# Sum of squares for the first RMS norm gathered on the vector engine, with the semaphore counts of both norm phases rewritten

A Trainium2 kernel in raw Bass, reviewed for correctness before it was run.

## The reference

~~~python
import jax, jax.numpy as jnp
from jax import lax
import numpy as np
D_MODEL = 2048
BATCH = 1
SEQ = 1024
DEPTH = 2
DEC_BATCH = 8
DEC_SEQ = 8
PAST_LEN = 2048
PAGE_SIZE = 128
N_A_LAYERS = DEPTH // 2
N_B_LAYERS = DEPTH - N_A_LAYERS
D_CONV = D_MODEL
CONV_WIDTH = 31
HEAD_DIM = 64
N_HEADS = D_MODEL // HEAD_DIM
N_KV_HEADS = max(N_HEADS // 8, 1)
GROUP = N_HEADS // N_KV_HEADS
Q_WIDTH = N_HEADS * HEAD_DIM
KV_WIDTH = N_KV_HEADS * HEAD_DIM
WINDOW = 128
ATTN_BLOCK = WINDOW
RMS_EPS = 1e-6
LN_EPS = 1e-5
kernel_name = 'conformer_swa_sink_yoco_step'
def rms_norm(x, g):
    xf = x.astype(jnp.float32)
    y = xf * lax.rsqrt(jnp.mean(xf * xf, axis=-1, keepdims=True) + RMS_EPS)
    return (y * g.astype(jnp.float32)).astype(x.dtype)
def layer_norm(x, g, b):
    xf = x.astype(jnp.float32)
    mu = jnp.mean(xf, axis=-1, keepdims=True)
    xc = xf - mu
    var = jnp.mean(xc * xc, axis=-1, keepdims=True)
    y = xc * lax.rsqrt(var + LN_EPS) * g.astype(jnp.float32) + b.astype(jnp.float32)
    return y.astype(x.dtype)
def conv_mixer(u, buf, w_in, conv_w, conv_b, ln_g, ln_b, w_out):
    z = u @ w_in
    a, b, gate = jnp.split(z, 3, axis=-1)
    c = a * jax.nn.sigmoid(b)
    full = jnp.concatenate([buf.astype(c.dtype), c], axis=1)
    y = lax.conv_general_dilated(
        full, conv_w[:, None, :].astype(c.dtype), window_strides=(1,), padding='VALID',
        dimension_numbers=('NWC', 'WIO', 'NWC'), feature_group_count=D_CONV)
    y = y + conv_b
    y = jax.nn.silu(layer_norm(y, ln_g, ln_b))
    out = (y * jax.nn.silu(gate)) @ w_out
    return out, full[:, -(CONV_WIDTH - 1):]
def sink_softmax(s, mask, sink):
    s = jnp.where(mask, s, -jnp.inf)
    m = jnp.maximum(jnp.max(s, axis=-1, keepdims=True), sink)
    p = jnp.exp(s - m)
    return p / (jnp.sum(p, axis=-1, keepdims=True) + jnp.exp(sink - m))
def swa_prompt(q, k, v, sinks):
    n, t = q.shape[:2]
    nb = t // ATTN_BLOCK
    qb = q.reshape(n, nb, ATTN_BLOCK, N_KV_HEADS, GROUP, HEAD_DIM)
    def band(x):
        xb = x.reshape(n, nb, ATTN_BLOCK, N_KV_HEADS, HEAD_DIM)
        prev = jnp.pad(xb, ((0, 0), (1, 0), (0, 0), (0, 0), (0, 0)))[:, :-1]
        return jnp.concatenate([prev, xb], axis=2)
    kb, vb = band(k), band(v)
    s = jnp.einsum('bnqkgd,bnjkd->bnkgqj', qb, kb,
                   preferred_element_type=jnp.float32) * (HEAD_DIM ** -0.5)
    blk = jnp.arange(nb)[:, None, None]
    qpos = blk * ATTN_BLOCK + jnp.arange(ATTN_BLOCK)[None, :, None]
    kpos = (blk - 1) * ATTN_BLOCK + jnp.arange(2 * ATTN_BLOCK)[None, None, :]
    diff = qpos - kpos
    mask = ((diff >= 0) & (diff < WINDOW) & (kpos >= 0))[None, :, None, None]
    p = sink_softmax(s, mask, sinks.astype(jnp.float32).reshape(N_KV_HEADS, GROUP, 1, 1))
    o = jnp.einsum('bnkgqj,bnjkd->bnqkgd', p.astype(v.dtype), vb)
    return o.reshape(n, t, Q_WIDTH)
def swa_sample(q, k_all, v_all, qpos, kpos, sinks):
    n, t = q.shape[:2]
    qg = q.reshape(n, t, N_KV_HEADS, GROUP, HEAD_DIM)
    s = jnp.einsum('bqkgd,bjkd->bkgqj', qg, k_all,
                   preferred_element_type=jnp.float32) * (HEAD_DIM ** -0.5)
    diff = qpos[:, None] - kpos[None, :]
    mask = ((diff >= 0) & (diff < WINDOW) & (kpos[None, :] >= 0))[None, None, None]
    p = sink_softmax(s, mask, sinks.astype(jnp.float32).reshape(N_KV_HEADS, GROUP, 1, 1))
    o = jnp.einsum('bkgqj,bjkd->bqkgd', p.astype(v_all.dtype), v_all)
    return o.reshape(n, t, Q_WIDTH)
def trunk(x, conv_state, cache_k, cache_v, past_len, norm_pre, norm_post, w_in_a, conv_w,
          conv_b, ln_g, ln_b, w_out_a, kv_norm, w_kv, w_in_b, sinks, w_out_b):
    n, t = x.shape[:2]
    h = x
    new_conv = []
    new_k = new_v = None
    attend = None
    for layer in range(DEPTH):
        u = rms_norm(h, norm_pre[layer])
        if layer < N_A_LAYERS:
            o, buf = conv_mixer(u, conv_state[layer], w_in_a[layer], conv_w[layer], conv_b[layer],
                                ln_g[layer], ln_b[layer], w_out_a[layer])
            new_conv.append(buf)
        else:
            if layer == N_A_LAYERS:
                kv = rms_norm(h, kv_norm) @ w_kv
                k, v = jnp.split(kv, 2, axis=-1)
                k = k.reshape(n, t, N_KV_HEADS, HEAD_DIM)
                v = v.reshape(n, t, N_KV_HEADS, HEAD_DIM)
                if cache_k is None:
                    keep = min(WINDOW, t)
                    new_k, new_v = k[:, -keep:], v[:, -keep:]
                    attend = lambda q, sk, k=k, v=v: swa_prompt(q, k, v, sk)
                else:
                    w_buf = cache_k.shape[1]
                    k_all = jnp.concatenate([cache_k.astype(k.dtype), k], axis=1)
                    v_all = jnp.concatenate([cache_v.astype(v.dtype), v], axis=1)
                    kpos = jnp.concatenate([past_len - w_buf + jnp.arange(w_buf),
                                            past_len + jnp.arange(t)])
                    qpos = past_len + jnp.arange(t)
                    new_k, new_v = k_all[:, -w_buf:], v_all[:, -w_buf:]
                    attend = lambda q, sk, k_all=k_all, v_all=v_all, qpos=qpos, kpos=kpos: \
                        swa_sample(q, k_all, v_all, qpos, kpos, sk)
            j = layer - N_A_LAYERS
            z = u @ w_in_b[j]
            q, gate = jnp.split(z, 2, axis=-1)
            q = q.reshape(n, t, N_HEADS, HEAD_DIM)
            o = (attend(q, sinks[j]) * jax.nn.silu(gate)) @ w_out_b[j]
        h = h + rms_norm(o, norm_post[layer])
    return h, jnp.stack(new_conv), new_k, new_v
def setup_inputs(seed: int = 0) -> dict:
    key = jax.random.key(seed)
    ks = jax.random.split(key, 20)
    f32 = jnp.float32
    w_buf = min(WINDOW, PAST_LEN)
    nrm = lambda k, shape, scale: jax.random.normal(k, shape, f32) * scale
    return {
        'x_prompt': nrm(ks[0], (BATCH, SEQ, D_MODEL), 1.0),
        'x_sample': nrm(ks[1], (DEC_BATCH, DEC_SEQ, D_MODEL), 1.0),
        'state_conv': nrm(ks[2], (N_A_LAYERS, DEC_BATCH, CONV_WIDTH - 1, D_CONV), 0.5),
        'cache_k': nrm(ks[3], (DEC_BATCH, w_buf, N_KV_HEADS, HEAD_DIM), 1.0),
        'cache_v': nrm(ks[4], (DEC_BATCH, w_buf, N_KV_HEADS, HEAD_DIM), 1.0),
        'norm_pre': 1.0 + nrm(ks[5], (DEPTH, D_MODEL), 0.05),
        'norm_post': 1.0 + nrm(ks[6], (DEPTH, D_MODEL), 0.05),
        'w_in_a': nrm(ks[7], (N_A_LAYERS, D_MODEL, 3 * D_CONV), D_MODEL ** -0.5),
        'conv_w': nrm(ks[8], (N_A_LAYERS, CONV_WIDTH, D_CONV), CONV_WIDTH ** -0.5),
        'conv_b': nrm(ks[9], (N_A_LAYERS, D_CONV), 0.02),
        'ln_g': 1.0 + nrm(ks[10], (N_A_LAYERS, D_CONV), 0.05),
        'ln_b': nrm(ks[11], (N_A_LAYERS, D_CONV), 0.02),
        'w_out_a': nrm(ks[12], (N_A_LAYERS, D_CONV, D_MODEL), D_CONV ** -0.5),
        'kv_norm': 1.0 + nrm(ks[13], (D_MODEL,), 0.05),
        'w_kv': nrm(ks[14], (D_MODEL, 2 * KV_WIDTH), D_MODEL ** -0.5),
        'w_in_b': nrm(ks[15], (N_B_LAYERS, D_MODEL, 2 * Q_WIDTH), D_MODEL ** -0.5),
        'sinks': nrm(ks[16], (N_B_LAYERS, N_HEADS), 1.0),
        'w_out_b': nrm(ks[17], (N_B_LAYERS, Q_WIDTH, D_MODEL), Q_WIDTH ** -0.5),
    }
def reference(x_prompt, x_sample, state_conv, cache_k, cache_v, norm_pre, norm_post, w_in_a,
              conv_w, conv_b, ln_g, ln_b, w_out_a, kv_norm, w_kv, w_in_b, sinks, w_out_b):
    conv0 = jnp.zeros((N_A_LAYERS, x_prompt.shape[0], CONV_WIDTH - 1, D_CONV), x_prompt.dtype)
    y_prompt, state_conv_prompt, cache_k_prompt, cache_v_prompt = trunk(
        x_prompt, conv0, None, None, 0, norm_pre, norm_post, w_in_a, conv_w, conv_b, ln_g, ln_b,
        w_out_a, kv_norm, w_kv, w_in_b, sinks, w_out_b)
    y_sample, state_conv_sample, cache_k_sample, cache_v_sample = trunk(
        x_sample, state_conv, cache_k, cache_v, PAST_LEN, norm_pre, norm_post, w_in_a, conv_w,
        conv_b, ln_g, ln_b, w_out_a, kv_norm, w_kv, w_in_b, sinks, w_out_b)
    return (y_prompt, y_sample, state_conv_prompt, cache_k_prompt, cache_v_prompt,
            state_conv_sample, cache_k_sample, cache_v_sample)
_drawn_inputs = setup_inputs
def setup_inputs(seed=0):
    import zlib
    import numpy as np
    out = dict(_drawn_inputs(seed))
    spreads = {}
    factors = {'sinks': 4.076}
    for name, (base, spread) in spreads.items():
        noise = np.random.default_rng([zlib.crc32(name.encode()), seed]).standard_normal(out[name].shape)
        drawn = base * np.exp(spread * noise) if base else spread * noise
        out[name] = __import__('jax').numpy.asarray(drawn.astype(out[name].dtype))
    for name, factor in factors.items():
        out[name] = (out[name] * factor).astype(out[name].dtype)
    return out
~~~

## The kernel before

This version passed the check below.

Parts that the change does not touch are left out, as marked.

~~~python
from contextlib import ExitStack
import concourse.bass as bass
from concourse import mybir
F32 = mybir.dt.float32
F32R = mybir.dt.float32r
U8 = mybir.dt.uint8
ALU = mybir.AluOpType
ACT = mybir.ActivationFunctionType
AX = mybir.AxisListType
P = 128
D = 2048
KT = D // P
TP = 1024
SB, SS = 8, 8
TS = SB * SS
T = TP + TS
CHUNKS = [(0, 364), (364, 364), (728, 360)]
CW = 31
HIST = CW - 1
SEG = HIST + SS
HD = 64
NKV = 4
BLK = 128
NB = TP // BLK
RMS_EPS, LN_EPS = 1e-6, 1e-5
NEG = -1e30
N_GLU, N_GATE, N_OUTA, N_KV, N_QG, N_OUTB, N_END = 0, 32, 48, 64, 68, 100, 116
NQ = 4
C_PRE0, C_PRE1, C_KVN, C_POST0, C_POST1, C_CB, C_LG, C_LB = range(0, 128, 16)
C_CW = 128
C_SINK = C_CW + KT * CW
C_SROW = C_SINK + 32
NCOLS = C_SROW + 8
WORK = 11000
ORDER = (KT - 2, KT - 1) + tuple(range(KT - 2))
POOL_STEPS = (1, 4, 7, 10, 13)
H_SLOTS = 5
EARLY = 2
A_LOADS = (range(KT), range(KT - 1), range(2, KT), range(KT), range(2, KT))
B_LOADS = {2: (range(KT), 3), 4: (range(KT), H_SLOTS)}
# ... lines 41 to 49 left out
def trunk_kernel(nc, x_t, state_t, ck_t, cv, w, cols_in, y_t, scp_t, ckp_t, cvp, scs_t, cks_t, cvs):
    ctx = ExitStack()
    with ctx:
        def sb(name, shape, dt=F32):
            return ctx.enter_context(nc.sbuf_tensor(name, shape, dt))
        def sem(name):
            return ctx.enter_context(nc.semaphore(name))
        y_d = nc.dram_tensor("conv_scratch", (KT, P, T), F32, kind="Internal").ap()
        s_d = nc.dram_tensor("branch_scratch", (KT, P, T), F32, kind="Internal").ap()
        o_d = nc.dram_tensor("out_scratch", (KT, P, T), F32, kind="Internal").ap()
        h_d = nc.dram_tensor("resid_scratch", (KT, P, T), F32, kind="Internal").ap()
        k_d = nc.dram_tensor("k_scratch", (NKV * HD, T), F32, kind="Internal").ap()
        v_d = nc.dram_tensor("v_scratch", (T, NKV * HD), F32, kind="Internal").ap()
# ... lines 63 to 75 left out
        z_odd = ctx.enter_context(nc.psum_tensor("z_odd", [P, 3, 512], F32))
        z_even = ctx.enter_context(nc.psum_tensor("z_even", [P, 3, 512], F32))
        aux = ctx.enter_context(nc.psum_tensor("aux", [P, 2, 512], F32))
        ZS = [z_even, z_odd]
# ... lines 80 to 103 left out
        x_in = [region(6 * T, T), region(7 * T, T), region(9 * T, T)]
        sq_h = [region(2 * T, T), region(3 * T, T)]
        r_b = region(0, T)
        kvb = [region(6 * T, T), region(7 * T, T), region(8 * T, T), region(9 * T, T)]
# ... lines 108 to 124 left out
        s_qk = aux1.rearrange("p (i k) -> p i k", i=4)
        p_t = z_even[:, 0, :].rearrange("p (i k) -> p i k", i=4)
        cols_in_sem = sem("cols_in_sem")
        consts_ready = sem("consts_ready")
        mask_turned = sem("mask_turned")
        masks_ready = sem("masks_ready")
        w_in = [sem(f"w_in{q}") for q in range(NQ)]
        w_gained = sem("w_gained")
        w_hi_ready = sem("w_hi_ready")
        w_lo_ready = sem("w_lo_ready")
        w_used = sem("w_used")
        z_read = sem("z_read")
        a_in = [sem(f"a_in{i}") for i in range(4)]
        b_in = [sem(f"b_in{i}") for i in range(H_SLOTS)]
        u_hi_ready = sem("u_hi_ready")
        u_lo_ready = sem("u_lo_ready")
        sq_ready = sem("sq_ready")
        sq_summed = sem("sq_summed")
        var_ready = sem("var_ready")
        root_ready = sem("root_ready")
        r_ready = sem("r_ready")
        pe_passed = sem("pe_passed")
        dve_passed = sem("dve_passed")
        pool_passed = sem("pool_passed")
        dve_step = sem("dve_step")
        pool_step = sem("pool_step")
        sig_ready = sem("sig_ready")
        sigr_ready = sem("sigr_ready")
        hist_in = sem("hist_in")
        tap0_ready = sem("tap0_ready")
        conv_ready = sem("conv_ready")
        tap = sem("tap")
        ys_ready = sem("ys_ready")
# ... lines 158 to 202 left out
        fin_out = [sem(f"fin_out{i}") for i in range(H_SLOTS)]
        def ge(eng, s, v):
            if not (isinstance(v, int) and v <= 0):
                eng.wait_ge(s, v)
        def chunk(ap, c):
            return ap[:, CHUNKS[c][0]:CHUNKS[c][0] + CHUNKS[c][1]]
        def residual(eng, i, step, done):
# ... lines 210 to 215 left out
            eng.wait_ge(b_in[i % H_SLOTS], b_count(4, i))
            eng.tensor_tensor(h, h, o, ALU.add).then_inc(done, 1)
        block = ctx.enter_context(nc.Block())
        @block.sync
        def _(sp):
# ... lines 221 to 226 left out
            for k in range(KT):
                if k < NQ:
                    load_w(0, k)
                if k >= 4:
                    sp.wait_ge(u_lo_ready, k - 3)
                    sp.wait_ge(sq_ready, k - 3)
                sp.dma_start(x_st[k % 4], x_t[k]).then_inc(a_in[k % 4], 16)
            load_w(1)
            sp.wait_ge(u_lo_ready, KT)
            sp.wait_ge(sq_ready, KT)
            def glu_loads(j):
                ge(sp, state_out, 32 * j)
# ... lines 239 to 263 left out
            for k in range(KT - 1):
                if k == 2:
                    sp.wait_ge(s_ready, KT - 1)
                if k >= 4:
                    sp.wait_ge(u_lo_ready, KT + k - 3)
                sp.wait_ge(s_out, 16 * (k + 1))
                sp.dma_start(s_st[k % 4], s_d[k]).then_inc(a_in[k % 4], 16)
# ... lines 271 to 278 left out
            for i, k in enumerate(ORDER):
# ... lines 280 to 284 left out
                if i >= 4:
                    sp.wait_ge(u_lo_ready, 2 * KT + i - 3)
                    sp.wait_ge(sq_ready, KT + i - 3)
                    sp.wait_ge(h_out[i % 4], 16 * (i // 4))
                if i >= 2:
# ... lines 290 to 323 left out
            for k in range(KT):
# ... lines 325 to 328 left out
                elif k >= 4:
                    sp.wait_ge(u_lo_ready, 3 * KT + k - 3)
                sp.wait_ge(ss_out, 16 * (k // 4 + 1))
                sp.wait_ge(sb_out, 16 * (k + 2))
# ... lines 333 to 341 left out
            for i in range(4):
                sp.wait_ge(h_out[i], 16 * KT // 4)
            sp.wait_ge(u_lo_ready, 4 * KT)
            for i, k in enumerate(ORDER):
                if i == 3:
# ... lines 347 to 350 left out
                if i >= 4:
                    sp.wait_ge(pool_y_fin if i - 4 in POOL_STEPS else y_fin, done_before(i - 4, i - 4 in POOL_STEPS))
                if i >= 2:
                    sp.wait_ge(o_out[k % 2], 16 * (KT // 2 - 1 + k // 2 + 1))
# ... lines 355 to 360 left out
        def _(pe):
            def tile(n, z, before_k=None, after_k=None, order=range(KT)):
                ge(pe, z_read, n - 1)
                seen = [0] * NQ
                for i, k in enumerate(order):
                    if before_k is not None:
                        before_k(i)
                    q, at = k // 4, P * (k % 4)
                    if seen[q] == 0:
                        pe.wait_ge(w_lo_ready, NQ * n + q + 1)
                    seen[q] += 1
                    for c in range(3):
                        o = z[:, c, 0:CHUNKS[c][1]]
                        pe.matmul(o, w_hi[:, q, at:at + P], chunk(u_hi[:, k, :], c), start=(i == 0), stop=False)
                        pe.matmul(o, w_hi[:, q, at:at + P], chunk(u_lo[:, k, :], c), start=False, stop=False)
                    for c in range(3):
                        mm = pe.matmul(z[:, c, 0:CHUNKS[c][1]], w_lo[:, q, at:at + P], chunk(u_hi[:, k, :], c),
                                       start=False, stop=(i == KT - 1))
                    if seen[q] == 4:
                        mm.then_inc(w_used, 1)
                    if after_k is not None:
                        after_k(i)
            def sum_sq(k, base, sq):
                pe.wait_ge(sq_ready, base + k + 1)
                for c in range(3):
                    mm = pe.matmul(z_odd[:, c, 0:CHUNKS[c][1]], ones[:, :], chunk(sq[k % 2], c),
                                   start=(k == 0), stop=(k == KT - 1))
                mm.then_inc(sq_summed, 1)
            def sum_o(layer, n):
                pe.wait_ge(o_added, (KT - 1) * (layer + 1))
                pe.wait_ge(z_read, n - 1)
                for c in range(3):
                    pe.matmul(z_even[:, c, 0:CHUNKS[c][1]], ones[:, :], chunk(acc_o, c), start=True, stop=False)
                pe.wait_ge(z_read, n)
                for c in range(3):
                    mm = pe.matmul(z_even[:, c, 0:CHUNKS[c][1]], ones[:, :], chunk(sq_o[1], c), start=False, stop=True)
                mm.then_inc(o_summed, 1)
            pe.wait_ge(consts_ready, 6)
            pe.transpose(aux[:, 0, 0:SS], causal_ts[0:SS, :], ident[0:SS, 0:SS]).then_inc(mask_turned, 1)
            tile(0, z_even, lambda k: pe.wait_ge(u_lo_ready, k + 1), lambda k: sum_sq(k, 0, in_sq0))
            pe.wait_ge(r_ready, 1)
            tile(1, z_odd)
            with pe.Fori(1, KT) as i:
                tile(2 * i, z_even)
                tile(2 * i + 1, z_odd)
            tile(N_GATE, z_even)
            tile(N_GATE + 1, z_odd)
            pe.wait_ge(y_added, KT)
            for c in range(3):
                ge(pe, ln_read, c)
                pe.matmul(aux[:, 0, 0:CHUNKS[c][1]], ones[:, :], chunk(acc_y, c), start=True, stop=True)
                pe.matmul(aux[:, 1, 0:CHUNKS[c][1]], ones[:, :], chunk(acc_y2, c), start=True, stop=True
                          ).then_inc(ln_sum, 1)
            with pe.Fori(1, KT // 2) as i:
                tile(N_GATE + 2 * i, z_even)
                tile(N_GATE + 2 * i + 1, z_odd)
            tile(N_OUTA, z_even, lambda k: pe.wait_ge(u_lo_ready, KT + k + 1))
            tile(N_OUTA + 1, z_odd)
            with pe.Fori(1, KT // 2) as i:
                tile(N_OUTA + 2 * i, z_even)
                tile(N_OUTA + 2 * i + 1, z_odd)
            sum_o(0, N_KV)
            pe.wait_ge(r_ready, 2)
            def before_h(k):
                pe.wait_ge(u_lo_ready, 2 * KT + k + 1)
            def after_h(k):
                if k == 0:
                    pe.wait_ge(z_read, N_KV)
                sum_sq(k, KT, sq_h)
            tile(N_KV, z_even, before_h, after_h, ORDER)
            pe.wait_ge(r_ready, 3)
            tile(N_KV + 1, z_odd)
            tile(N_KV + 2, z_even)
            for t in range(2):
                pe.wait_ge(z_read, N_KV + t + 1)
                for part in range(3):
                    ge(pe, vt_read, 3 * t + (1 if part == 2 else 0))
                    if part < 2:
                        for b in range(4):
                            mm = pe.transpose(aux[:, part, P * b:P * b + P],
                                              kvb[t][:, P * (4 * part + b):P * (4 * part + b) + P], ident[:, :])
                    else:
                        mm = pe.transpose(aux[0:TS, 0, 0:P], kvb[t][:, TP:T], ident[:, :])
                    mm.then_inc(vt_ready, 1)
            tile(N_KV + 3, z_odd)
            def scores(g, jj, u):
                p, hh = u % 2, u // 2
                pe.wait_ge(s_free, 17 * g + 4 * jj + u + 1)
                for i in range(4):
                    b = 4 * hh + i
                    lo = BLK if b == 0 else 0
                    mm = pe.matmul(s_qk[:, i, lo:2 * BLK], qf[HD * p:HD * p + HD, BLK * b:BLK * b + BLK],
                                   kd[HD * p:HD * p + HD, BLK * (b - 1) + lo:BLK * b + BLK], start=True, stop=True)
                mm.then_inc(s_done, 1)
            def turn(g, jj, u):
                idx = 17 * g + 4 * jj + u
                pe.wait_ge(p_ready, idx + 1)
                pe.wait_ge(pt_read, idx + 1)
                for i in range(4):
                    mm = pe.transpose(p_t[:, i, :], sc[u][:, i, :], ident[:, :])
                mm.then_inc(pt_done, 1)
            def values(g, jj, u):
                p, hh = u % 2, u // 2
                pe.wait_ge(pt_read, 17 * g + 4 * jj + u + 2)
                for i in range(4):
                    b = 4 * hh + i
                    o = z_even[HD * p:HD * p + HD, 1 + hh, BLK * i:BLK * i + BLK]
                    mm = pe.matmul(o, vd[:, b, :], pc[:, i, :], start=True, stop=(b == 0))
                    if b > 0:
                        mm = pe.matmul(o, vd[:, b - 1, :], pp[:, i, :], start=False, stop=True)
                mm.then_inc(pv_done, 1)
            def sample_scores(g):
                pe.wait_ge(s_free, 17 * g + 17)
# ... lines 474 to 476 left out
                for i in range(4):
                    p, bh = i // 2, i % 2
                    rows = slice(HD * p, HD * p + HD)
                    for r in range(4):
# ... lines 481 to 483 left out
                        mm = pe.matmul(s_qk[32 * r:32 * r + 32, i, P:P + SS], qs_m[rows, b, :],
                                       kd[rows, TP + SS * b:TP + SS * b + SS], start=True, stop=True)
                mm.then_inc(s_done, 1)
            def sample_values(g):
                pe.wait_ge(pt_read, 17 * g + 16 + 2)
                pe.wait_ge(o_read, 9 * g + 7 + 1)
                pe.sem_inc(pe_passed, 1)
                for i in range(4):
                    p, bh = i // 2, i % 2
                    for r in range(4):
# ... lines 494 to 496 left out
                        mm = pe.matmul(o, vn[0:SS, b, :], pc[0:SS, i, 32 * r:32 * r + 32], start=False, stop=True)
                mm.then_inc(pv_done, 1)
            def heads(g, jj, samples):
                n = N_QG + 8 * g + 2 * jj
                pe.wait_ge(o_read, 9 * g + 2 * jj + 1)
                tile(n, z_even)
                def beside(k):
# ... lines 504 to 526 left out
                    elif k == 14:
                        values(g, jj, 3)
                        if samples:
                            turn(g, 4, 0)
                tile(n + 1, z_odd, None, beside)
                if samples:
                    sample_values(g)
            with pe.Fori(0, NKV) as g:
                with pe.Fori(0, 3) as jj:
                    heads(g, jj, False)
                heads(g, 3, True)
            pe.wait_ge(o_read, 9 * NKV + 1)
            tile(N_OUTB, z_even, lambda k: pe.wait_ge(u_lo_ready, 3 * KT + k + 1))
            tile(N_OUTB + 1, z_odd)
            with pe.Fori(1, KT // 2) as i:
                tile(N_OUTB + 2 * i, z_even)
                tile(N_OUTB + 2 * i + 1, z_odd)
            sum_o(1, N_END)
        @block.scalar
        def _(act):
            def split_w(n, q, gained=False):
                if gained:
                    act.wait_ge(w_gained, NQ * (n - N_KV) + q + 1)
                else:
                    act.wait_ge(w_in[q], 16 * (n + 1))
                ge(act, w_used, NQ * (n - 1) + q + 1)
                act.activation(w_hi[:, q, :], w_raw[:, q, :], ACT.Copy).then_inc(w_hi_ready, 1)
            def root(r, count):
                act.wait_ge(var_ready, count)
                act.activation(r, r, ACT.Sqrt).then_inc(root_ready, 1)
            act.wait_ge(cols_in_sem, 16)
            for k in range(KT):
                if k < NQ:
                    split_w(0, k)
                act.wait_ge(a_in[k % 4], a_count(0, k))
                act.activation(u_hi[:, k, :], x_st[k % 4], ACT.Copy, scale=cols[:, C_PRE0 + k:C_PRE0 + k + 1]
                               ).then_inc(u_hi_ready, 1)
                ge(act, sq_summed, k - 1)
                act.activation(in_sq0[k % 2], x_st[k % 4], ACT.Square).then_inc(sq_ready, 1)
            root(r_a, 1)
            for q in range(NQ):
                split_w(1, q)
            def read_conv(j):
                act.wait_ge(conv_ready, j + 1)
                act.wait_ge(ys_ready, j + 1)
                ge(act, y_added, j)
                ge(act, y_out, 16 * j)
                bias = cols[:, bass.ds(C_CB + j, 1)]
                act.activation(y_st[:, 0:TP], aux1, ACT.Copy)
                act.activation(y_st[:, TP:T], ys, ACT.Identity, bias=bias)
                act.activation(y_sq[:, 0:TP], aux1, ACT.Square)
                act.activation(y_sq[:, TP:T], ys, ACT.Square, bias=bias).then_inc(y_ready, 1)
                act.wait_ge(y_ready, j + 1)
                act.dma_start(y_d[bass.ds(j, 1)].rearrange("o p t -> (o p) t"), y_st).then_inc(y_out, 16)
# ... lines 581 to 625 left out
            def split_s(p, k):
                act.wait_ge(a_in[k % 4], a_count(p, k))
                act.wait_ge(w_used, NQ * ((N_OUTA if p == 1 else N_OUTB) - 1) + k // 4 + 1)
                act.activation(u_hi[:, k, :], (s_st if p == 1 else b_st)[k % 4], ACT.Copy).then_inc(u_hi_ready, 1)
            silu_gate(KT - 2, 0)
            silu_y(KT - 2, 0)
# ... lines 632 to 644 left out
            def read_o(j, par, layer):
                n = (N_OUTB if layer else N_OUTA) + j
                z = ZS[par]
                act.wait_ge(w_used, NQ * (n + 1))
                ge(act, o_out[par], 16 * ((KT // 2 - 1) * layer) + 8 * (j - par))
                ge(act, o_added, (KT - 1) * layer + j - 1)
                for c in range(3):
                    zc = z[:, c, 0:CHUNKS[c][1]]
                    act.activation(chunk(ob_o[par], c), zc, ACT.Copy,
                                   scale=cols[:, bass.ds((C_POST1 if layer else C_POST0) + j, 1)])
                    ins = act.activation(chunk(sq_o[par], c), zc, ACT.Square)
                ins.then_inc(z_read, 1)
                if isinstance(j, int) and j >= KT - 2:
# ... lines 658 to 660 left out
            def out_step(j, par, layer):
                n = (N_OUTB if layer else N_OUTA) + j
                read_o(j, par, layer)
                for q in range(NQ):
                    split_w(n + 2, q)
            act.wait_ge(s_ready, KT)
            act.wait_ge(u_lo_ready, 2 * KT)
            out_step(0, 0, 0)
            out_step(1, 1, 0)
            with act.Fori(1, KT // 2 - 1) as i:
                out_step(2 * i, 0, 0)
                out_step(2 * i + 1, 1, 0)
            read_o(KT - 2, 0, 0)
            for q in range(NQ):
                split_w(N_KV, q, True)
            read_o(KT - 1, 1, 0)
            root(r_o, 3)
            for i, k in enumerate(ORDER):
                act.wait_ge(h_ready, i + 1)
                act.activation(u_hi[:, k, :], h_st[i % 4], ACT.Copy).then_inc(u_hi_ready, 1)
                act.wait_ge(sq_summed, KT + i - 1)
                act.activation(sq_h[i % 2], h_st[i % 4], ACT.Square).then_inc(sq_ready, 1)
                act.dma_start(h_d[k], h_st[i % 4]).then_inc(h_out[i % 4], 16)
            root(r_b, 4)
            for q in range(NQ):
                split_w(N_KV + 1, q, True)
            for q in range(NQ):
                split_w(N_KV + 2, q, True)
            act.dma_start(cks_t[:, :, 0:P - SS], ck_t[:, :, SS:P]).then_inc(cache_out, 16)
            act.dma_start(cvs[:, 0:P - SS, :], cv[:, SS:P, :]).then_inc(cache_out, 16)
            for q in range(NQ):
                split_w(N_KV + 3, q, True)
            for t in range(2):
                for part in range(3):
                    act.wait_ge(vt_ready, 3 * t + part + 1)
                    if t == 0 and part == 0:
                        act.wait_ge(r_ready, 3)
                    if part < 2:
                        act.activation(vt[t][:, 4 * part:4 * part + 4, :].rearrange("p b c -> p (b c)"),
                                       aux[:, part, :], ACT.Copy).then_inc(vt_read, 1)
                    else:
                        act.activation(vt[t][0:TS, NB, :], aux[0:TS, 0, 0:P], ACT.Copy).then_inc(vt_read, 1)
                act.wait_ge(vt_read, 3 * t + 3)
# ... lines 704 to 716 left out
            def copy_prev(g, jj, u):
                act.wait_ge(s_done, 17 * g + 4 * jj + u + 1)
                first = 1 if u // 2 == 0 else 0
                act.activation(sc[u][:, first:4, :], s_qk[:, first:4, 0:BLK], ACT.Copy).then_inc(s_copied, 1)
            def exps(idx, u):
# ... lines 722 to 779 left out
            for i, k in enumerate(ORDER):
                act.wait_ge(pool_y_fin if i in POOL_STEPS else y_fin, done_before(i, i in POOL_STEPS))
                act.dma_start(y_t[k], h_in[i % H_SLOTS]).then_inc(fin_out[i % H_SLOTS], 16)
        @block.gpsimd
        def _(pool):
# ... lines 785 to 800 left out
            pool.memset(ident[:, :], 0.0).then_inc(pool_step, 1)
            pool.memset(ones[:, :], 1.0).then_inc(pool_step, 1)
            pool.memset(causal_t[:, :], 1.0).then_inc(pool_step, 1)
            pool.memset(causal_ts[:, :], 1.0).then_inc(pool_step, 1)
            pool.memset(work[:, 9000:9000 + P], 1.0).then_inc(pool_step, 1)
            pool.wait_ge(pool_step, 5)
            tmp = work[:, 9000:9000 + P]
            pool.affine_select(out=ident[:, :], in_=ident[:, :], compare_op=ALU.not_equal, fill=1.0, base=0,
                               pattern=[[-1, P]], channel_multiplier=1).then_inc(consts_ready, 1)
            pool.affine_select(out=tmp, in_=tmp, compare_op=ALU.is_ge, fill=0.0, base=0,
                               pattern=[[-1, P]], channel_multiplier=1).then_inc(consts_ready, 1)
            pool.affine_select(out=causal_t[:, :], in_=causal_t[:, :], compare_op=ALU.is_ge, fill=0.0, base=0,
                               pattern=[[1, P]], channel_multiplier=-1).then_inc(consts_ready, 1)
            pool.affine_select(out=causal_ts[:, :].rearrange("p (r t) -> p r t", t=SS),
                               in_=causal_ts[:, :].rearrange("p (r t) -> p r t", t=SS),
                               compare_op=ALU.is_ge, fill=0.0, base=0,
                               pattern=[[0, P // SS], [1, SS]], channel_multiplier=-1).then_inc(consts_ready, 1)
            pool.memset(cp[:, 0:HIST], 0.0).then_inc(consts_ready, 1)
            pool.wait_ge(consts_ready, 5)
            pool.tensor_copy(causal[:, :], tmp).then_inc(consts_ready, 1)
            pool.wait_ge(cols_in_sem, 16)
            for q in range(NQ):
                rest_w(0, q)
            pool.wait_ge(sq_summed, KT)
            pool.memset(acc_y, 0.0).then_inc(pool_step, 1)
            pool.memset(acc_y2, 0.0).then_inc(pool_step, 1)
            for q in range(NQ):
                rest_w(1, q)
            STEPS_J = 11
            def add_y(j):
                pool.wait_ge(y_ready, j + 1)
                pool.wait_ge(pool_step, 7)
                if not (isinstance(j, int) and j == 0):
                    pool.wait_ge(y_added, j)
                pool.tensor_tensor(acc_y, acc_y, y_st, ALU.add)
                pool.tensor_tensor(acc_y2, acc_y2, y_sq, ALU.add).then_inc(y_added, 1)
            def glu(j):
                pool.wait_ge(sig_ready, j + 1)
                pool.wait_ge(r_ready, 1)
                pool.tensor_tensor(sig, sig, r_a, ALU.mult).then_inc(sigr_ready, 1)
                for q in range(NQ):
                    rest_w(2 * j + 2, q)
# ... lines 843 to 846 left out
                pool.wait_ge(z_read, 2 * j + 2)
                ge(pool, ys_ready, j)
                pool.wait_ge(hist_in, 16 * (j + 1))
                pr = prod.rearrange("p (b t k) -> p b t k", b=4, t=SS)
                full = cs.ap
                for half in range(2):
# ... lines 853 to 862 left out
                    for m, other in ((15, 16), (8, 8), (4, 4), (2, 2)):
                        pool.tensor_tensor(pm[:, :, 0:m], pm[:, :, 0:m], pm[:, :, other:other + m], ALU.add
                                           ).then_inc(pool_step, 1)
                        at = at + 1
# ... lines 867 to 909 left out
            def add_o(j, par, layer):
                n = (N_OUTB if layer else N_OUTA) + j
                pool.wait_ge(z_read, n + 1)
                ge(pool, o_added, (KT - 1) * layer + j)
                pool.tensor_tensor(acc_o, acc_o, sq_o[par], ALU.add).then_inc(o_added, 1)
            def out_step(j, par, layer):
                add_o(j, par, layer)
# ... lines 917 to 928 left out
            for i, k in enumerate(ORDER):
                pool.wait_ge(u_hi_ready, 2 * KT + i + 1)
                pool.tensor_tensor(u_lo[:, k, :], h_st[i % 4], u_hi[:, k, :].bitcast(F32), ALU.subtract
                                   ).then_inc(u_lo_ready, 1)
            gained_w(N_KV + 1, C_KVN)
            gained_w(N_KV + 2, C_KVN)
# ... lines 935 to 980 left out
        def _(dve):
# ... lines 982 to 986 left out
            def inv_rms(r, z, count):
                for c in range(3):
                    ins = dve.tensor_scalar(chunk(r, c), z[:, c, 0:CHUNKS[c][1]], 1.0 / D, RMS_EPS, ALU.mult, ALU.add)
                ins.then_inc(var_ready, 1)
                dve.wait_ge(root_ready, count)
                dve.reciprocal(r, r).then_inc(r_ready, 1)
            def read_z(n, z, out, by):
                dve.wait_ge(w_used, NQ * (n + 1))
                for c in range(3):
                    ins = dve.tensor_tensor(chunk(out, c), z[:, c, 0:CHUNKS[c][1]], chunk(by, c), ALU.mult)
                ins.then_inc(z_read, 1)
            for s, v in ((s_free, 1), (pt_read, 1), (pv_done, 1), (o_read, 1), (sb_out, 16), (so_free, 1)):
                dve.sem_inc(s, v)
            dve.wait_ge(mask_turned, 1)
            dve.tensor_copy(causal_s[:, :], aux[:, 0, 0:SS]).then_inc(masks_ready, 1)
            dve.wait_ge(cols_in_sem, 16)
            for k in range(KT):
                dve.wait_ge(u_hi_ready, k + 1)
                dve.scalar_tensor_tensor(out=u_lo[:, k, :], in0=x_st[k % 4],
                                         scalar=cols[:, C_PRE0 + k:C_PRE0 + k + 1],
                                         in1=u_hi[:, k, :].bitcast(F32), op0=ALU.mult, op1=ALU.subtract
                                         ).then_inc(u_lo_ready, 1)
            dve.wait_ge(sq_summed, KT)
            inv_rms(r_a, z_odd, 1)
            dve.wait_ge(r_ready, 1)
            read_z(0, z_even, sig, r_a)
            def glu(j, nxt):
                dve.wait_ge(w_used, NQ * (2 * j + 2))
                dve.wait_ge(sigr_ready, j + 1)
                ge(dve, ys_ready, j)
                ge(dve, state_out, 32 * j)
                ge(dve, conv_ready, j)
                n0, n1 = CHUNKS[0][1], CHUNKS[1][1]
                dve.tensor_tensor(cp[:, HIST:HIST + n0], z_odd[:, 0, 0:n0], chunk(sig, 0), ALU.mult)
                dve.tensor_tensor(cp[:, HIST + n0:HIST + n0 + n1], z_odd[:, 1, 0:n1], chunk(sig, 1), ALU.mult)
                left = TP - n0 - n1
                dve.tensor_tensor(cp[:, HIST + n0 + n1:HIST + TP], z_odd[:, 2, 0:left],
                                  sig[:, n0 + n1:TP], ALU.mult)
                dve.tensor_tensor(cs[:, :, HIST:SEG], z_odd[:, 2, left:left + TS].rearrange("p (b t) -> p b t", b=SB),
                                  sig[:, TP:T].rearrange("p (b t) -> p b t", b=SB), ALU.mult).then_inc(z_read, 1)
                dve.wait_ge(z_read, 2 * j + 2)
# ... lines 1028 to 1030 left out
                for i in range(2, CW):
                    if i > 2:
                        dve.wait_ge(tap, (CW - 1) * j + i - 2)
                    acc = odd_taps if i % 2 else aux1
                    dve.scalar_tensor_tensor(out=acc, in0=cp[:, i:i + TP],
                                             scalar=cols[:, bass.ds(C_CW + j * CW + i, 1)], in1=acc,
                                             op0=ALU.mult, op1=ALU.add).then_inc(tap, 1)
                    if i == CW // 2 and nxt:
                        read_z(2 * j + 2, z_even, sig, r_a)
                dve.wait_ge(tap, (CW - 1) * j + CW - 1)
                dve.tensor_tensor(aux1, aux1, odd_taps, ALU.add).then_inc(conv_ready, 1)
            glu(0, True)
            with dve.Fori(1, KT - 1) as j:
                glu(j, True)
            glu(KT - 1, False)
            read_z(N_GATE, z_even, gg0[0], r_a)
            dve.wait_ge(state_out, 32 * KT)
            for c in range(3):
                dve.wait_ge(ln_sum, c + 1)
                mu, var = chunk(acc_y, c), chunk(acc_y2, c)
                sq = chunk(s_st0, c)
                ln = CHUNKS[c][1]
                dve.tensor_scalar(mu, aux[:, 0, 0:ln], 1.0 / D, None, ALU.mult)
# ... lines 1054 to 1066 left out
            def gate_step(j, par):
                if not (isinstance(j, int) and j == 0):
                    ge(dve, s_ready, j - 1)
                    read_z(N_GATE + j, ZS[par], gg0[par], r_a)
                norm_y(j, par)
            gate_step(0, 0)
# ... lines 1073 to 1077 left out
            def rest_s(p, k):
                dve.wait_ge(u_hi_ready, KT * p + k + 1)
                at = s_st0 if p == 1 and k == KT - 1 else (s_st if p == 1 else b_st)[k % 4]
                dve.tensor_tensor(u_lo[:, k, :], at, u_hi[:, k, :].bitcast(F32), ALU.subtract
                                  ).then_inc(u_lo_ready, 1)
            norm_y(KT - 1, 1)
            for k in range(KT - 4):
                rest_s(1, k)
            dve.wait_ge(s_ready, KT - 2)
            read_z(N_GATE + KT - 1, ZS[1], gg0[1], r_a)
            for k in range(KT - 4, KT):
                rest_s(1, k)
            dve.wait_ge(o_summed, 1)
            inv_rms(r_o, z_even, 3)
            dve.wait_ge(r_ready, 2)
            for i in range(KT):
                if i >= 2:
                    dve.wait_ge(a_in[i % 4], a_count(2, i))
                link(dve.tensor_tensor(h_st[i % 4], h_st[i % 4], r_o, ALU.mult))
                dve.wait_ge(b_in[i % 3], b_count(2, i))
                dve.tensor_tensor(h_st[i % 4], h_st[i % 4], x_in[i % 3], ALU.add).then_inc(h_ready, 1)
            for i in range(4):
                dve.wait_ge(h_out[i], 16 * KT // 4)
            dve.wait_ge(sq_summed, 2 * KT)
            inv_rms(r_b, z_odd, 4)
            dve.wait_ge(r_ready, 3)
            dve.wait_ge(u_lo_ready, 3 * KT)
            for t in range(4):
                read_z(N_KV + t, ZS[t % 2], kvb[t], r_b)
            def row_max(g, jj, u):
                idx = 17 * g + 4 * jj + u
                st = stats[:, 28 * u:28 * u + 28]
                sink = cols[:, bass.ds(C_SINK + 8 * g + 2 * jj + u % 2, 1)]
                if u // 2 == 0:
                    link(dve.memset(sc[u][:, 0, :], NEG))
                dve.wait_ge(s_copied, idx + 1)
                dve.sem_inc(dve_passed, 1)
                dve.copy_predicated(sc[u], causal[:, :].unsqueeze(1).to_broadcast([P, 4, P]),
                                    s_qk[:, :, BLK:2 * BLK]).then_inc(s_free, 1)
# ... lines 1117 to 1119 left out
                link(dve.tensor_scalar(st[:, 4:8], st[:, 0:4], -1.0, None, ALU.mult))
                dve.tensor_scalar(st[:, 8:12], st[:, 4:8], sink, None, ALU.add).then_inc(max_ready, 1)
            def normalise(idx, u):
                st = stats[:, 28 * u:28 * u + 28]
                dve.wait_ge(exp_ready, idx + 1)
                link(dve.tensor_tensor(st[:, 20:24], st[:, 16:20], st[:, 12:16], ALU.add))
                link(dve.reciprocal(st[:, 24:28], st[:, 20:24]))
                dve.tensor_tensor(sc[u], sc[u], st[:, 24:28].unsqueeze(2).to_broadcast([P, 4, P]), ALU.mult
# ... lines 1128 to 1133 left out
            def read_o(g, jj, hh):
                dve.wait_ge(pv_done, 17 * g + 4 * jj + 2 * hh + 1 + 2)
                if hh == 0:
                    dve.wait_ge(sb_out, 16 * (4 * g + jj + 1))
                dve.tensor_copy(ob[:, 512 * hh:512 * hh + 512], z_even[:, 1 + hh, :]).then_inc(o_read, 1)
            def sample_max(g):
                idx = 17 * g + 16
                st = stats[:, 0:28]
                srow = cols[:, bass.ds(C_SROW + 2 * g, 2)].unsqueeze(2).to_broadcast([P, 2, 2])
                two = lambda a: st[:, a:a + 4].rearrange("p (a b) -> p a b", a=2)
                dve.wait_ge(s_copied, idx + 1)
                dve.sem_inc(dve_passed, 1)
# ... lines 1146 to 1151 left out
                link(dve.tensor_scalar(st[:, 4:8], st[:, 0:4], -1.0, None, ALU.mult))
                dve.tensor_tensor(two(8), two(4), srow, ALU.add).then_inc(max_ready, 1)
            def heads(g, jj, samples=False, last=False):
                n = N_QG + 8 * g + 2 * jj
# ... lines 1156 to 1191 left out
            LINKS_J = 4 * (3 + 2 + 1) + 2
            LINKS_G = 4 * LINKS_J + 4 + 2 + 1
# ... lines 1194 to 1211 left out
def kernel(**inputs):
# ... lines 1213 to 1233 left out
    rows = np.tile(np.repeat(sinks.reshape(NKV, 4, 2).transpose(1, 0, 2).reshape(4, 8), SS, axis=0), (4, 1))
# ... lines 1235 to 1250 left out
    args = [nc.dram_tensor(n, v.shape, mb.dt.from_np(v.dtype), kind="ExternalInput").ap() for n, v in arrays.items()]
    args += [nc.dram_tensor(n, s, mb.dt.float32, kind="ExternalOutput").ap() for n, s in outs]
# ... lines 1253 to 1263 left out
~~~

## The change

The first RMS norm used to sum x² by sending each of the 16 squared tiles through three ones-matmuls, woven into the first weight tile. The new version lets the vector engine add the squared tiles into `r_a`, so the tensor engine needs only three ones-matmuls at the end. Tile 0 on PE is then no longer interrupted, and ACT no longer waits for PE before it reuses a square buffer. A new semaphore `sq_added` counts the additions, and every count on `sq_summed` is lowered to match, including those in the later norm.

~~~diff
--- before.py
+++ after.py
@@ -138,8 +138,9 @@
         b_in = [sem(f"b_in{i}") for i in range(H_SLOTS)]
         u_hi_ready = sem("u_hi_ready")
         u_lo_ready = sem("u_lo_ready")
         sq_ready = sem("sq_ready")
+        sq_added = sem("sq_added")
         sq_summed = sem("sq_summed")
         var_ready = sem("var_ready")
         root_ready = sem("root_ready")
         r_ready = sem("r_ready")
@@ -379,13 +380,13 @@
                     if seen[q] == 4:
                         mm.then_inc(w_used, 1)
                     if after_k is not None:
                         after_k(i)
-            def sum_sq(k, base, sq):
-                pe.wait_ge(sq_ready, base + k + 1)
+            def sum_sq(i):
+                pe.wait_ge(sq_ready, KT + i + 1)
                 for c in range(3):
-                    mm = pe.matmul(z_odd[:, c, 0:CHUNKS[c][1]], ones[:, :], chunk(sq[k % 2], c),
-                                   start=(k == 0), stop=(k == KT - 1))
+                    mm = pe.matmul(z_odd[:, c, 0:CHUNKS[c][1]], ones[:, :], chunk(sq_h[i % 2], c),
+                                   start=(i == 0), stop=(i == KT - 1))
                 mm.then_inc(sq_summed, 1)
             def sum_o(layer, n):
                 pe.wait_ge(o_added, (KT - 1) * (layer + 1))
                 pe.wait_ge(z_read, n - 1)
@@ -396,9 +397,13 @@
                     mm = pe.matmul(z_even[:, c, 0:CHUNKS[c][1]], ones[:, :], chunk(sq_o[1], c), start=False, stop=True)
                 mm.then_inc(o_summed, 1)
             pe.wait_ge(consts_ready, 6)
             pe.transpose(aux[:, 0, 0:SS], causal_ts[0:SS, :], ident[0:SS, 0:SS]).then_inc(mask_turned, 1)
-            tile(0, z_even, lambda k: pe.wait_ge(u_lo_ready, k + 1), lambda k: sum_sq(k, 0, in_sq0))
+            tile(0, z_even, lambda k: pe.wait_ge(u_lo_ready, k + 1))
+            pe.wait_ge(sq_added, KT - 1)
+            for c in range(3):
+                mm = pe.matmul(z_odd[:, c, 0:CHUNKS[c][1]], ones[:, :], chunk(r_a, c), start=True, stop=True)
+            mm.then_inc(sq_summed, 1)
             pe.wait_ge(r_ready, 1)
             tile(1, z_odd)
             with pe.Fori(1, KT) as i:
                 tile(2 * i, z_even)
@@ -425,9 +430,9 @@
                 pe.wait_ge(u_lo_ready, 2 * KT + k + 1)
             def after_h(k):
                 if k == 0:
                     pe.wait_ge(z_read, N_KV)
-                sum_sq(k, KT, sq_h)
+                sum_sq(k)
             tile(N_KV, z_even, before_h, after_h, ORDER)
             pe.wait_ge(r_ready, 3)
             tile(N_KV + 1, z_odd)
             tile(N_KV + 2, z_even)
@@ -560,10 +565,10 @@
                     split_w(0, k)
                 act.wait_ge(a_in[k % 4], a_count(0, k))
                 act.activation(u_hi[:, k, :], x_st[k % 4], ACT.Copy, scale=cols[:, C_PRE0 + k:C_PRE0 + k + 1]
                                ).then_inc(u_hi_ready, 1)
-                ge(act, sq_summed, k - 1)
-                act.activation(in_sq0[k % 2], x_st[k % 4], ACT.Square).then_inc(sq_ready, 1)
+                ge(act, sq_added, k - 2)
+                act.activation(in_sq0[k % 2] if k else r_a, x_st[k % 4], ACT.Square).then_inc(sq_ready, 1)
             root(r_a, 1)
             for q in range(NQ):
                 split_w(1, q)
             def read_conv(j):
@@ -677,9 +682,10 @@
             root(r_o, 3)
             for i, k in enumerate(ORDER):
                 act.wait_ge(h_ready, i + 1)
                 act.activation(u_hi[:, k, :], h_st[i % 4], ACT.Copy).then_inc(u_hi_ready, 1)
-                act.wait_ge(sq_summed, KT + i - 1)
+                if i >= 2:
+                    act.wait_ge(sq_summed, i)
                 act.activation(sq_h[i % 2], h_st[i % 4], ACT.Square).then_inc(sq_ready, 1)
                 act.dma_start(h_d[k], h_st[i % 4]).then_inc(h_out[i % 4], 16)
             root(r_b, 4)
             for q in range(NQ):
@@ -820,9 +826,9 @@
             pool.tensor_copy(causal[:, :], tmp).then_inc(consts_ready, 1)
             pool.wait_ge(cols_in_sem, 16)
             for q in range(NQ):
                 rest_w(0, q)
-            pool.wait_ge(sq_summed, KT)
+            pool.wait_ge(sq_summed, 1)
             pool.memset(acc_y, 0.0).then_inc(pool_step, 1)
             pool.memset(acc_y2, 0.0).then_inc(pool_step, 1)
             for q in range(NQ):
                 rest_w(1, q)
@@ -1005,9 +1011,13 @@
                 dve.scalar_tensor_tensor(out=u_lo[:, k, :], in0=x_st[k % 4],
                                          scalar=cols[:, C_PRE0 + k:C_PRE0 + k + 1],
                                          in1=u_hi[:, k, :].bitcast(F32), op0=ALU.mult, op1=ALU.subtract
                                          ).then_inc(u_lo_ready, 1)
-            dve.wait_ge(sq_summed, KT)
+                if k:
+                    dve.wait_ge(sq_ready, k + 1)
+                    ge(dve, sq_added, k - 1)
+                    dve.tensor_tensor(r_a, r_a, in_sq0[k % 2], ALU.add).then_inc(sq_added, 1)
+            dve.wait_ge(sq_summed, 1)
             inv_rms(r_a, z_odd, 1)
             dve.wait_ge(r_ready, 1)
             read_z(0, z_even, sig, r_a)
             def glu(j, nxt):
@@ -1097,9 +1107,9 @@
                 dve.wait_ge(b_in[i % 3], b_count(2, i))
                 dve.tensor_tensor(h_st[i % 4], h_st[i % 4], x_in[i % 3], ALU.add).then_inc(h_ready, 1)
             for i in range(4):
                 dve.wait_ge(h_out[i], 16 * KT // 4)
-            dve.wait_ge(sq_summed, 2 * KT)
+            dve.wait_ge(sq_summed, KT + 1)
             inv_rms(r_b, z_odd, 4)
             dve.wait_ge(r_ready, 3)
             dve.wait_ge(u_lo_ready, 3 * KT)
             for t in range(4):
~~~

## The check

The check is the build for the chip, then a run in the instruction-level simulator with its race detector on. The run must end, and the outputs must be finite and agree with the reference within bounds. The ways it can end:

A. it passes
B. a data race: two accesses to the same memory (SBUF, PSUM or DRAM) that nothing orders, a PSUM bank conflict among them
C. a semaphore race: a wait that different increments can meet, or an increment or clear that is not ordered with a wait and can change what the wait sees
D. deadlock or hang: instructions wait on each other for ever, whether the build finds the cycle, the simulator stops, or the run times out
E. NaN or inf turns up in an output or on the way
F. wrong values: finite, but they differ from the reference by more than the check allows
G. a read of memory that was never written or still holds another tile's data, or an access out of bounds
H. the build refuses the kernel: no space, an operand or instruction that the hardware rules do not allow, or a check of the builder such as low-precision accumulation
I. the chip stops the program with an error

## The review, before the run

**`in_sq0` ring (ACT writes, DVE reads).** Tile 0 goes to `r_a`, tiles 1 to 15 to `in_sq0[k % 2]`. Before tile k, ACT does `ge(act, sq_added, k - 2)`. The previous user of that slot is tile k-2, and its addition is increment number k-2, because tile 0 adds nothing. For k=3 the wait is 1, the addition of tile 1. For k=15 it is 13, the addition of tile 13. Tiles 1 and 2 are first uses of their slots. Safe.

**`r_a` accumulation.** At k=1 DVE waits `sq_ready >= 2`. ACT is the only incrementer and works in order, so this covers the write of `r_a` at k=0. Each later addition waits `sq_added >= k - 1`, which orders the in-place read after the preceding DVE write. The Trainium skill's vector engine page says that the engine's per-op DRAIN does not make a same-engine read-after-write safe. The total is 15, and PE waits `KT - 1` = 15.

**`r_a` handover.** PE reads `chunk(r_a, c)` and increments `sq_summed` on the last of three matmuls. The skill's TensorE page says matmuls complete in program order, so one increment covers all three. DVE waits `sq_summed >= 1` before `inv_rms` overwrites `r_a`. ACT's root waits on `var_ready`.

**`z_odd`.** The three banks get one `start=True, stop=True` matmul each. `inv_rms` reads them after `sq_summed`. `tile(1, z_odd)` is behind `pe.wait_ge(r_ready, 1)`, so no bank is shared in flight.

**`sq_summed` counts.** Phase one gives 1 and the later norm gives 16, 17 in all. The later square i reuses `sq_h[i % 2]` after sum i-2, which is increment 1 + (i-1) = i, and the code waits for i. Dropping the wait for i = 0 and 1 loses nothing: those old waits were met in phase one, and `h_ready` orders the later work. DVE waits `KT + 1` = 17. `sq_ready` still makes 16 increments in phase one, so `KT + i + 1` in `sum_sq` holds.

**`acc_y`, `acc_y2` memsets.** Pool waits `sq_summed >= 1`. PE reaches that increment after `u_lo_ready` 16 (tile 0) and `sq_added` 15. DVE reaches the latter only after `sq_ready` 16. So all reads of `x_st` and `in_sq0` have ended.

**Input reuse and deadlock.** SP still waits on `u_lo_ready` and `sq_ready` before reloading `x_st`. ACT at k needs DVE's addition k-2, and DVE's addition k needs ACT's square k. Neither waits for PE within the loop. DVE's earlier `mask_turned` wait needs only PE's transpose and Pool's constants. No cycle appears.

**Numerics and shapes.** Fifteen fp32 additions precede the ones-matmul, which is harmless for a mean of squares. `r_a` is used at full width T by `read_z`, and the three chunks cover 364 + 364 + 360 = 1088 columns, so no unwritten column is read.

**Least trusted: where `r_a` lives.** Its definition is not shown. Before, its first write came after `sq_summed` reached 16. Now ACT writes it at k=0, after only `cols_in_sem`, the first weight split and the first input load. It must therefore avoid `x_st`, `in_sq0` and Pool's scratch `work[:, 9000:9000 + P]`, and ACT has no wait on `consts_ready` before that write. The slot at 8T spans 8704 to 9791 and would contain the scratch; 6T or 7T would not. `cp` is live together with `r_a` in the conv phase, so those two are disjoint. The visible 11000 columns leave room for seven T-wide buffers plus the scratch. Choosing `r_a` as accumulator implies that the map permits the overlap in time with `x_st` and `in_sq0`. The scratch at 9000 cannot be closed from the visible code; an overlap there would be reported as a data race. A stale `sq_summed` wait in an unshown line would hang, but the visible users of the semaphore are all updated.

Chances: A 70%, B 15%, C 1%, D 4%, E 1%, F 5%, G 2%, H 1%, I 1%.

Forecast: A

## The result

The version passed the check.

## Which parts matter

Each of these was run through the same check:

- the change without its part at lines 564 to 681 (from `ge(act, sq_summed, k - 1)`) of the kernel before: read memory that it had not written, or went out of bounds ("RuntimeError: Attempt to read data for sbuf tensor work (id: 18) accessed memory that's uninitialized")
- the change without its part at lines 1009 to 1101 (from `dve.wait_ge(sq_summed, KT)`) of the kernel before: deadlocked ("DeadlockException: Deadlock detected! / simulate(): machine quiescent with 35 timeline(s) still parked — deadlock: /   core 0 I-1219: parked on SemWait { wait: SyncWait { sync_type: semaphore, id: 123, ant_name: Some("u_lo_ready"), wait_mode: sem_ge_imm, wait_value: Some(5), wait_reg: None }, receive_overhead_ns: 12 }")

## Why

The change replaces sixteen PE summations by fifteen DVE additions and one PE summation. It holds because every buffer and count involved moved together.

**The first value of `r_a`.** The addition `dve.tensor_tensor(r_a, r_a, in_sq0[k % 2], ALU.add)` reads its own output buffer, so something must have written `r_a` first. ACT does so at k=0 through `in_sq0[k % 2] if k else r_a`. DVE starts adding at k=1 after `dve.wait_ge(sq_ready, k + 1)`, which is 2, so the squares of k=0 and k=1 have finished.

The run without the ACT part decides this place. There both first squares go to `in_sq0`, and the old wait `ge(act, sq_summed, k - 1)` is 0 or less at k=0 and k=1. So `sq_ready` reaches 2 and DVE's first addition may start. `in_sq0[1]` is written by then, but `r_a` is not. That fits the uninitialised read of `work`; that the bytes are `r_a` is worked out from the code, as the message names only the tensor.

**The two-slot `in_sq0` ring.** Before square k, ACT waits `ge(act, sq_added, k - 2)`. From k=3 on, tile k-2 used the same slot, and its addition is increment k-2, since tile 0 adds nothing. A wait of k-3 would let ACT overwrite a slot that DVE may still be reading, a race (not run). A wait of k-1 would still end, because DVE's addition k-1 does not need square k (not run).

The run without the DVE part shows the other side of this wait. In ACT's order at k=3, the copy into `u_hi` comes first, then the wait for `sq_added` 1, then the square and all later copies. In that run DVE makes no addition, so the semaphore stays at 0 and ACT stops there. `u_hi_ready` stands at 4, and DVE can make only four `u_lo` tiles. PE stands before step k=4 of tile 0 with `pe.wait_ge(u_lo_ready, k + 1)`, which is 5. That agrees with the reported wait for `u_lo_ready` 5.

**Additions in sequence.** `ge(dve, sq_added, k - 1)` makes each addition wait for the one before. Without it, an in-place update would have no wait that covers the update just before it (not run).

**Handover to PE and back.** PE waits `sq_added` 15, runs three matmuls over `chunk(r_a, c)`, and increments `sq_summed` once. DVE waits for 1 before `inv_rms` overwrites `r_a`. `tile(1, z_odd)` stays behind `r_ready` 1, so the banks are read before they are reused.

**The lowered counts.** `sq_summed` now ends at 1 + 16 = 17. In the second norm, square i reuses the slot of sum i-2, which brings the count to i; the code waits for i. The final DVE wait is `KT + 1` = 17. Either old wait left alone would hang by count: ACT's `KT + i - 1` asks for 15 at i=0, when the count is 1, and DVE's `2 * KT` asks for 32. Neither run reached that point. `sq_ready` still gives 16 increments in the first phase, so `KT + i + 1` stays right.

**What remains unsettled.** The clean pass shows that no unordered overlap of `r_a` with Pool's scratch was found, but not the column where `r_a` begins. The PE and Pool parts were not left out separately, and no run shows a gain in time.

## On a chip

The Trainium skill's SBUF page says that a VectorE instruction with two SBUF inputs contends with a GpSimd instruction that reads SBUF, so the new additions may block Pool instructions, or be blocked by them, in ways that the correctness check does not measure. The waits counted above order the accesses they cover whatever the timing. Nothing shown settles speed on a chip.

## The review in hindsight

The forecast was right. The step that decided it was counting each semaphore with numbers: the ring wait as increment k-2, the 15 additions against `KT - 1`, and 17 as the new total of `sq_summed`. Both runs with a part left out agree with how the review saw these pieces depend on each other. One shows that the k=0 square into `r_a` must come before the first addition. The other shows that ACT really relies on DVE's increments.

The review rightly named the placement of `r_a` as the least trusted point, because ACT now writes it much earlier and waits on no Pool constant. The 15% for B was a fair reading of an address that the visible code does not give, and the pass with the race detector answers it.

One step was weak. "Choosing `r_a` as accumulator implies that the map permits the overlap in time" takes the choice itself as evidence. What could be argued from code was the order of writers; the layout had to stay open, as the next sentence admits for the scratch.

## What to carry to other kernels

When a sum moves from PSUM accumulation to an in-place SBUF addition, find the write that gives the accumulator its first value; without it the first addition reads memory that was never written or that holds old data. When one engine's increments take over the release of a buffer ring, recount every wait on the old and the new semaphore, in later phases too. A producer left waiting on an increment that nobody makes stops its consumers, and the reported wait may be on another semaphore further down the chain.
